# A change to a kernel

A Trainium2 kernel in Tile. Each change is traced through the code before it is run; then its result is given, and at the end why.

## The inputs

From the reference program:

~~~python
D_MODEL = 1024
BATCH = 1
SEQ = 512
DEPTH = 1
A_HEADS = 8
A_GROUPS = 2
A_HPG = A_HEADS // A_GROUPS
HEAD_DIM = 64
A_WIDTH = A_HEADS * HEAD_DIM
KV_WIDTH = A_GROUPS * HEAD_DIM
CMP_BLOCK = 32
CMP_STRIDE = 16
CMP_HIDDEN = 128
SLC_BLOCK = 64
SLC_TOP_N = 16
WINDOW = 512
Q_BLOCK = 128
ROPE_THETA = 10000.0
FORCE_SCORE = 1e30
B_HEADS = 4
B_KDIM = 128
B_VDIM = 128
B_FWIDTH = B_HEADS * B_KDIM
B_WIDTH = B_HEADS * B_VDIM
CHUNK = 64
NORM_EPS = 1e-5
IN_SPLITS = (A_WIDTH,
             6 * KV_WIDTH,
             A_HEADS * 3,
             A_WIDTH,
             B_FWIDTH,
             B_FWIDTH,
             B_WIDTH,
             B_WIDTH,
             D_MODEL,
             D_MODEL)
IN_WIDTH = sum(IN_SPLITS)
SPLIT_POINTS = tuple(int(v) for v in np.cumsum(IN_SPLITS)[:-1])
kernel_name = "nsa_hgrn2_gated_parallel_deepnorm"
_drawn_inputs = setup_inputs
def setup_inputs(seed: int = 0) -> dict:
    key = jax.random.key(seed)
    ks = jax.random.split(key, 20)
    beta = (8 * DEPTH) ** -0.25
    nrm = lambda k, shape, s: jax.random.normal(k, shape, jnp.float32) * s
    return {
        "x": nrm(ks[0], (BATCH, SEQ, D_MODEL), 1.0),
        "w_in": nrm(ks[1], (DEPTH, D_MODEL, IN_WIDTH), D_MODEL ** -0.5),
        "b_in": nrm(ks[2], (DEPTH, IN_WIDTH), 0.01),
        "pe_cmp_k": nrm(ks[3], (DEPTH, CMP_BLOCK, HEAD_DIM), 0.1),
        "w_cmp_k1": nrm(ks[4], (DEPTH, CMP_BLOCK * HEAD_DIM, CMP_HIDDEN), (CMP_BLOCK * HEAD_DIM) ** -0.5),
        "w_cmp_k2": nrm(ks[5], (DEPTH, CMP_HIDDEN, HEAD_DIM), CMP_HIDDEN ** -0.5),
        "pe_cmp_v": nrm(ks[6], (DEPTH, CMP_BLOCK, HEAD_DIM), 0.1),
        "w_cmp_v1": nrm(ks[7], (DEPTH, CMP_BLOCK * HEAD_DIM, CMP_HIDDEN), (CMP_BLOCK * HEAD_DIM) ** -0.5),
        "w_cmp_v2": nrm(ks[8], (DEPTH, CMP_HIDDEN, HEAD_DIM), CMP_HIDDEN ** -0.5),
        "hgrn_lb_logits": nrm(ks[9], (DEPTH + 1, B_FWIDTH), 0.1),
        "hgrn_norm_g": 1.0 + nrm(ks[10], (DEPTH, B_WIDTH), 0.01),
        "w_branch_a": nrm(ks[11], (DEPTH, A_WIDTH, D_MODEL), beta * A_WIDTH ** -0.5),
        "w_branch_b": nrm(ks[12], (DEPTH, B_WIDTH, D_MODEL), beta * B_WIDTH ** -0.5),
        "w_out": nrm(ks[13], (DEPTH, D_MODEL, D_MODEL), beta * D_MODEL ** -0.5),
        "ln_g": 1.0 + nrm(ks[14], (DEPTH, D_MODEL), 0.01),
        "ln_b": nrm(ks[15], (DEPTH, D_MODEL), 0.01),
    }
def setup_inputs(seed=0):
    import zlib
    import numpy as np
    out = dict(_drawn_inputs(seed))
    spreads = {}
    factors = {'b_in': 8.0,
     'pe_cmp_k': 8.0,
     'w_cmp_k1': 8.0,
     'w_cmp_k2': 8.0,
     'pe_cmp_v': 8.0,
     'w_cmp_v1': 5.123,
     'w_cmp_v2': 4.009,
     'hgrn_lb_logits': 8.0,
     'hgrn_norm_g': 8.0,
     'w_branch_a': 2.974,
     'ln_g': 5.75,
     'ln_b': 5.727}
    for name, (base, spread) in spreads.items():
        noise = np.random.default_rng([zlib.crc32(name.encode()), seed]).standard_normal(out[name].shape)
        drawn = base * np.exp(spread * noise) if base else spread * noise
        out[name] = __import__('jax').numpy.asarray(drawn.astype(out[name].dtype))
    for name, factor in factors.items():
        out[name] = (out[name] * factor).astype(out[name].dtype)
    return out
~~~

## The kernel

This version passes the check below.

~~~python
from contextlib import ExitStack
import numpy as np
import concourse.bass as bass
import concourse.tile as tile
from concourse import mybir
from concourse._compat import with_exitstack
F32 = mybir.dt.float32
F32R = mybir.dt.float32r
I32 = mybir.dt.int32
AF = mybir.ActivationFunctionType
ALU = mybir.AluOpType
AX = mybir.AxisListType
S = 512
DM = 1024
P = 128
KT = DM // P
NEG = -1.0e30
ALPHA = 2.0 ** 0.25
EPS = 1e-5
C_Q, C_KV, C_G, C_ZA, C_QB, C_F, C_I, C_ZB, C_GA, C_GB = (
    0, 512, 1280, 1304, 1816, 2328, 2840, 3352, 3864, 4888)
C_END = 5912
_COLS = {"kcmp": C_KV, "vcmp": C_KV + 128, "kslc": C_KV + 256, "v0": C_KV + 384,
         "kwin": C_KV + 512, "v1": C_KV + 640}
for _n, _c, _k in (("qb", C_QB, 4), ("q", C_Q, 4), ("zb", C_ZB, 4), ("za", C_ZA, 4),
                   ("ga", C_GA, 8), ("gb", C_GB, 8)):
    _COLS.update({"%s%d" % (_n, _i): _c + 128 * _i for _i in range(_k)})
SEQ = "kcmp vcmp kslc kwin q0 q1 v zb0 q2 zb1 q3 zb2 zb3 za0 za1 za2 za3".split()
M_TILES = ("qb0 qb1 qb2 qb3 " + " ".join(SEQ).replace(" v ", " v0 v1 ") + " "
           "ga0 gb0 ga1 gb1 ga2 gb2 ga3 gb3 ga4 gb4 ga5 gb5 ga6 gb6 ga7 gb7").split()
M_INDEX = {n: i for i, n in enumerate(M_TILES)}
NB = 4 + len(M_TILES)
NV, PV = 256 + 24, 320
BRANCH = [("b", 0), ("b", 2), ("b", 4), ("a", 0), ("a", 2), ("b", 6), ("a", 4), ("a", 6)]
def _columns(name):
    c = np.arange(_COLS[name], _COLS[name] + 128)
    if name[0] == "q" and name[1] != "b" or name[:2] == "za":
        c = _COLS[name[:-1] + "0"] + 64 * int(name[-1]) + np.r_[0:64, 256:320]
    return c
O_LB = NB
O_NG = O_LB + 8
O_PEK = O_NG + 4
O_PEV = O_PEK + 16
O_END = O_PEV + 16
K_ID, K_TRI, K_CM, K_RV, K_SM, K_COS, K_SIN, K_MASK, K_END = (
    0, 128, 256, 384, 388, 900, 1412, 1924, 2436)
D = dict(h0=8, h2=4, h3=6, h4=2, h5=8, h6=5, n0=3, n1=2, n2=10, c0=1, c1=6, c2=7, c3=7,
         r0=5, p0=5, p1=13, a0=1, a1=3, a2=1, a3=1, a4=1, a5=1, s0=14, s1=21, s2=0, s3=3)
class _Weave:
    def __init__(self):
        self.now, self.runs = 0, []
    def start(self, chain, delay=0):
        self.runs.append([chain, self.now + delay])
    def tick(self):
        for run in list(self.runs):
            if run[1] <= self.now:
                wait = next(run[0], None)
                if wait is None:
                    self.runs.remove(run)
                else:
                    run[1] = self.now + wait
        self.now += 1
    def drain(self):
        while self.runs:
            self.tick()
@with_exitstack
def layer_kernel(ctx: ExitStack, tc: tile.TileContext, xT, xn, w0, wi, wf, wv, small, brow, consts,
                 w1, w2, wbr, wout, lng, lnb, out):
    nc = tc.nc
    V, A, G = nc.vector, nc.scalar, nc.gpsimd
    class T:
        @staticmethod
        def matmul(*a, **k):
            return tc.keep_in_program_order(nc.tensor.matmul(*a, **k))
        @staticmethod
        def transpose(*a, **k):
            return tc.keep_in_program_order(nc.tensor.transpose(*a, **k))
    def dma(o, i):
        tc.keep_in_program_order(nc.sync.dma_start(o, i))
    cst = ctx.enter_context(tc.tile_pool(name="cst", bufs=1))
    strm = ctx.enter_context(tc.tile_pool(name="strm", bufs=3))
    t2 = ctx.enter_context(tc.tile_pool(name="t2", bufs=67))
    sm = ctx.enter_context(tc.tile_pool(name="sm", bufs=8))
    pa = ctx.enter_context(tc.tile_pool(name="pa", bufs=2, space=bass.MemoryType.PSUM))
    pss = ctx.enter_context(tc.tile_pool(name="pss", bufs=2, space=bass.MemoryType.PSUM))
    pst = ctx.enter_context(tc.tile_pool(name="pst", bufs=2, space=bass.MemoryType.PSUM))
    pso = ctx.enter_context(tc.tile_pool(name="pso", bufs=2, space=bass.MemoryType.PSUM))
    def T2(n=512, dt=F32):
        return t2.tile([P, n], dt, name="t2", tag="t2")
    def SM(n, name):
        return sm.tile([P, n], F32, name="sm_" + name, tag="sm")
    def PA():
        return pa.tile([P, 512], F32, name="pa", tag="pa")
    def PS():
        return pss.tile([P, 512], F32, name="pss", tag="pss")
    def PT():
        return pst.tile([P, 512], F32, name="pst", tag="pst")
    def PO():
        return pso.tile([P, 512], F32, name="pso", tag="pso")
    def dma_act(o, i):
        tc.keep_in_program_order(A.dma_start(o, i))
    def act_set(name):
        return tc.keep_in_program_order(A.preload_act_table_set(name)).ins
    def split2(src, dst_hi, dst_lo):
        A.copy(dst_hi, src)
        V.tensor_tensor(dst_lo, src, dst_hi.bitcast(F32), ALU.subtract)
    first = T2(), T2()
    halves = slice(0, 256), slice(256, 512)
    for n in halves:
        dma(first[0][:, n], xT[:, 0, n])
        dma_act(first[1][:, n], w0[0][:, n])
    act_set("sigmoid_and_others")
    zero = T2(128)
    V.memset(zero, 0.0)
    warm = PO()
    for _ in range(7):
        T.matmul(warm[:, 0:128], zero, zero, start=True, stop=True)
    sml = cst.tile([P, O_END], F32, name="sml")
    con = cst.tile([P, K_SM], F32, name="con")
    xh, xl = [], []
    fps = [PO(), PO(), PS(), PS()]
    for kt in range(KT):
        xr, wr = first if kt == 0 else (T2(), T2())
        if kt:
            dma(xr, xT[:, kt])
            dma(wr, w0[kt])
        if kt == 4:
            dma(sml, small)
        h, l, wh, wl = T2(dt=F32R), T2(dt=F32R), T2(dt=F32R), T2(dt=F32R)
        xh.append(h)
        xl.append(l)
        if kt == 0:
            for n in halves:
                A.copy(h[:, n], xr[:, n])
                tc.keep_in_program_order(V.tensor_copy(wh[:, n], wr[:, n]))
                tc.keep_in_program_order(V.tensor_tensor(l[:, n], xr[:, n], h[:, n].bitcast(F32), ALU.subtract))
                tc.keep_in_program_order(V.tensor_tensor(wl[:, n], wr[:, n], wh[:, n].bitcast(F32), ALU.subtract))
            for i, j in ((0, 0), (1, 0), (0, 1), (1, 1)):
                for a, b in ((wh, h), (wh, l), (wl, h)):
                    for m in (2 * j, 2 * j + 1):
                        T.matmul(fps[m][:, halves[i]], a[:, 128 * m:128 * m + 128], b[:, halves[i]],
                                 start=i == 0 and a is wh and b is h, stop=False)
            continue
        A.copy(h, xr)
        V.tensor_copy(wh, wr)
        V.tensor_tensor(l, xr, h.bitcast(F32), ALU.subtract)
        V.tensor_tensor(wl, wr, wh.bitcast(F32), ALU.subtract)
        for a, b in ((wh, h), (wh, l), (wl, h)):
            for m in range(4):
                T.matmul(fps[m], a[:, 128 * m:128 * m + 128], b, start=False,
                         stop=kt == KT - 1 and a is wl)
    order = M_TILES + ["br%s%d" % b for b in BRANCH]
    raws, parts = {}, {}
    def load(i):
        if i < len(order) and i not in raws:
            raws[i] = strm.tile([P, 1024], F32, name="wraw", tag="wraw")
            dma(raws[i], wf[i] if i < len(M_TILES) else wbr[i - len(M_TILES)])
    def split(i):
        if i < len(order) and i not in parts:
            hi = strm.tile([P, 1024], F32R, name="whi", tag="whi")
            lo = strm.tile([P, 1024], F32R, name="wlo", tag="wlo")
            split2(raws[i], hi, lo)
            parts[i] = hi, lo
    for i in range(3):
        load(i)
    smask, cosT, sinT, amask = [T2() for _ in range(4)]
    dma(con, consts[:, 0:K_SM])
    for i, t in enumerate((smask, cosT, sinT, amask)):
        dma(t, consts[:, K_SM + 512 * i:K_SM + 512 * i + 512])
    ident = con[:, K_ID:K_ID + 128]
    tri = con[:, K_TRI:K_TRI + 128].bitcast(I32)
    cmask = con[:, K_CM:K_CM + 128].rearrange("p (i n) -> p i n", n=32)
    rvalid = con[:, K_RV:K_RV + 4]
    def bias(m):
        return sml[:, m:m + 1]
    ones = cst.tile([P, 32], F32, name="ones")
    G.memset(ones, 1.0 / 128.0)
    hbias = cst.tile([P, NB], F32, name="hbias")
    epst = cst.tile([P, 1], F32, name="epst")
    G.memset(epst, EPS)
    V.tensor_scalar(hbias, sml[:, 0:NB], 0.5, None, ALU.mult)
    attn_sb = [T2() for _ in range(4)]
    for t in attn_sb:
        G.memset(t, 0.0)
    kcB = cst.tile([P, 64], F32, name="kcB")
    vv = cst.tile([P, 4, 2, 256], F32R, name="vv")
    asum = cst.tile([P, 4, 512], F32, name="asum")
    vcB = cst.tile([P, 4, 128], F32, name="vcB")
    G.memset(kcB, 0.0)
    G.memset(vcB, 0.0)
    split(0)
    sig_f = []
    for m in range(4):
        s = T2()
        A.activation(s, fps[m], AF.Sigmoid, bias=bias(m))
        sig_f.append(s)
    split(1)
    weave = _Weave()
    def proj(name):
        i = M_INDEX[name]
        load(i + 3)
        split(i + 2)
        hi, lo = parts[i]
        ps = PA()
        for kt in range(KT):
            if kt % 2 == 0:
                weave.tick()
            c = slice(128 * kt, 128 * kt + 128)
            T.matmul(ps, hi[:, c], xh[kt], start=kt == 0, stop=False)
            T.matmul(ps, hi[:, c], xl[kt], start=False, stop=False)
            T.matmul(ps, lo[:, c], xh[kt], start=False, stop=kt == KT - 1)
        return ps, 4 + i
    def proj_i(tt):
        c = slice(128 * tt, 128 * tt + 128)
        ps = PA()
        for kt in range(KT):
            if kt % 2 == 0:
                weave.tick()
            T.matmul(ps, xh[kt][:, c], wis[kt][0], start=kt == 0, stop=False)
            T.matmul(ps, xh[kt][:, c], wis[kt][1], start=False, stop=False)
            T.matmul(ps, xl[kt][:, c], wis[kt][0], start=False, stop=kt == KT - 1)
        v = T2()
        tc.keep_in_program_order(V.tensor_tensor(v, ps, bri, ALU.add))
        vi.append(v)
    vtail = []
    def split_vtail():
        for k in range(2):
            raw, hi, lo = T2(NV), T2(NV, F32R), T2(NV, F32R)
            dma(raw, wv[k])
            split2(raw, hi, lo)
            vtail.append((hi, lo))
    def proj_v():
        i = M_INDEX["v0"]
        load(i + 3)
        split(i + 2)
        load(i + 4)
        for tt in range(4):
            c = slice(128 * tt, 128 * tt + 128)
            ps = PA()
            for kt in range(KT):
                if kt % 4 == 0:
                    weave.tick()
                if kt < 6:
                    n = slice(PV * (kt % 3), PV * (kt % 3) + NV)
                    hi, lo = (t[:, n] for t in parts[i + kt // 3])
                else:
                    hi, lo = vtail[kt - 6]
                T.matmul(ps[:, 0:NV], xh[kt][:, c], hi, start=kt == 0, stop=False)
                T.matmul(ps[:, 0:NV], xh[kt][:, c], lo, start=False, stop=False)
                T.matmul(ps[:, 0:NV], xl[kt][:, c], hi, start=False, stop=kt == KT - 1)
            v = T2(NV)
            tc.keep_in_program_order(V.tensor_tensor(v, ps[:, 0:NV], brv, ALU.add))
            vd = vv[:, tt].rearrange("p b (g c) -> p b g c", c=64)
            v4 = v[:, 0:256].rearrange("p (b g c) -> p b g c", b=2, c=64)
            split2(v4, vd[:, :, 0:4:3], vd[:, :, 1:3])
            G.tensor_copy(gat[:, tt], v[:, 256:NV])
            vts.append(vv[:, tt])
        gates()
        split(i + 3)
    def silu_tile(name):
        ps, m = proj(name)
        s, dst = T2(), T2()
        A.activation(s, ps, AF.Sigmoid, bias=bias(m))
        V.scalar_tensor_tensor(dst, ps, bias(m), s, ALU.add, ALU.mult)
        return dst
    def evac(name):
        ps, m = proj(name)
        r = T2()
        A.activation(r, ps, AF.Identity, bias=bias(m))
        return r
    def chunks(ap):
        return ap.rearrange("p (t c s) -> p t c s", c=2, s=64)
    def transpose4(src, n=4):
        ps = PT()
        for j in range(n):
            T.transpose(ps[:, 128 * j:128 * j + 128], src[:, 128 * j:128 * j + 128], ident)
        return ps
    lbt = cst.tile([P, 8], F32, name="lbt")
    lb, oml = lbt[:, 0:4], lbt[:, 4:8]
    def lower_bounds():
        l0, l1 = sml[:, O_LB:O_LB + 4], sml[:, O_LB + 4:O_LB + 8]
        lmx, lex = SM(4, "lmx"), SM(8, "lex")
        V.tensor_tensor(lmx, l0, l1, ALU.max)
        V.tensor_tensor(lex[:, 0:4], l0, lmx, ALU.subtract)
        V.tensor_tensor(lex[:, 4:8], l1, lmx, ALU.subtract)
        A.activation(lex, lex, AF.Exp)
        V.tensor_tensor(lmx, lex[:, 0:4], lex[:, 4:8], ALU.add)
        V.reciprocal(lmx, lmx)
        V.tensor_tensor(lb, lex[:, 0:4], lmx, ALU.mult)
        V.tensor_scalar(oml, lb, -1.0, 1.0, ALU.mult, ALU.add)
    ob = [None] * 4
    klf, osq, exps, zs = {}, {}, [], {}
    ngh = cst.tile([P, 4], F32, name="ngh")
    V.tensor_scalar(ngh, sml[:, O_NG:O_NG + 4], 0.5, None, ALU.mult)
    def hgrn(h):
        k, lf = klf[h]
        b = T2()
        V.tensor_tensor_scan(b, smask, lf, 0.0, ALU.mult, ALU.add)
        bc, kc, qc = chunks(b), chunks(k), chunks(qs[h])
        bl = bc[:, :, :, 63]
        cm = SM(16, "cm").rearrange("p (w t c) -> p w t c", w=2, c=2)
        V.memset(cm[:, 0, :, 1], 0.0)
        V.tensor_copy(cm[:, 0, :, 0], bl[:, :, 0])
        V.tensor_tensor(cm[:, 1, :, 0], bl[:, :, 0], bl[:, :, 1], ALU.add)
        V.tensor_copy(cm[:, 1, :, 1], bl[:, :, 1])
        eb, e1, e2 = T2(), T2(), T2()
        for w, e in ((1, e2), (0, e1)):
            V.tensor_tensor(chunks(e), cm[:, w].unsqueeze(3).to_broadcast([P, 4, 2, 64]), bc, ALU.subtract)
        yield D["h2"]
        A.activation(e2, e2, AF.Exp)
        A.activation(e1, e1, AF.Exp)
        A.activation(eb, b, AF.Exp)
        ke = T2(256)
        kev = ke.rearrange("p (t s) -> p t s", s=64)
        A.activation(kev, bc[:, :, 0], AF.Exp, scale=-1.0)
        dlab = SM(4, "dlab")
        A.activation(dlab, cm[:, 1, :, 0], AF.Exp)
        V.tensor_tensor(e2, e2, k, ALU.mult)
        yield D["h3"]
        V.tensor_tensor(e1, e1, k, ALU.mult)
        qeM, qeo = T2(), T2(256)
        ebc, qmc = chunks(eb), chunks(qeM)
        qov = qeo.rearrange("p (t s) -> p t s", s=64)
        V.tensor_tensor(qov, qc[:, :, 1], ebc[:, :, 1], ALU.mult)
        V.tensor_tensor(kev, kev, kc[:, :, 0], ALU.mult)
        V.tensor_tensor(qmc[:, :, 0], qc[:, :, 0], ebc[:, :, 0], ALU.mult)
        V.tensor_tensor(qmc[:, :, 1], qov, ebc[:, :, 0, 63:64].to_broadcast([P, 4, 64]), ALU.mult)
        yield D["h4"]
        kMT = T2()
        ps = transpose4(e2, 3)
        A.copy(kMT[:, 0:384], ps[:, 0:384])
        pst_ = PS()
        for t in range(4):
            T.matmul(pst_[0:64, 128 * t:128 * t + 64], ke[:, 64 * t:64 * t + 64],
                     qeM[:, 128 * t:128 * t + 64], start=True, stop=True)
        for t in range(4):
            T.matmul(pst_[:, 128 * t + 64:128 * t + 128], e1[:, 128 * t:128 * t + 128],
                     qeo[:, 64 * t:64 * t + 64], start=True, stop=True)
        at = attn_sb[h]
        V.copy_predicated(at[0:64].rearrange("p (t s) -> p t s", s=128),
                          tri[0:64].unsqueeze(1).to_broadcast([64, 4, 128]),
                          pst_[0:64].rearrange("p (t s) -> p t s", s=128))
        V.copy_predicated(chunks(at[64:128])[:, :, 1],
                          tri[64:128, 64:128].unsqueeze(1).to_broadcast([64, 4, 64]),
                          chunks(pst_[64:128])[:, :, 1])
        yield D["h5"]
        while len(vi) < 4:
            yield 1
        vt = [vi[t][:, 128 * h:128 * h + 128] for t in range(4)]
        pu = PS()
        for t in range(3):
            c = slice(128 * t, 128 * t + 128)
            T.matmul(pu[:, c], kMT[:, c], vt[t], start=True, stop=True)
        st = T2()
        V.tensor_copy(st[:, 0:128], pu[:, 0:128])
        for t in (1, 2):
            c = slice(128 * t, 128 * t + 128)
            V.scalar_tensor_tensor(st[:, c], st[:, 128 * t - 128:128 * t], dlab[:, t:t + 1], pu[:, c],
                                   ALU.mult, ALU.add)
        yield D["h6"]
        po = PO()
        for t in range(4):
            c = slice(128 * t, 128 * t + 128)
            T.matmul(po[:, c], vt[t], at[:, c], start=t == 0, stop=False)
        for t in range(1, 4):
            c = slice(128 * t, 128 * t + 128)
            T.matmul(po[:, c], st[:, 128 * t - 128:128 * t], qeM[:, c], start=False, stop=t == 3)
        o, sq = T2(), T2()
        A.activation(sq, po, AF.Square)
        A.copy(o, po)
        osq[h] = o, sq
    def hgrn_norm():
        while len(osq) < 4:
            yield 1
        yield D["n0"]
        pm = PS()
        for h in range(4):
            T.matmul(pm[32 * h:32 * h + 32], ones, osq[h][1], start=True, stop=True)
        rs = T2()
        V.tensor_scalar(rs, pm, EPS, None, ALU.add)
        yield D["n1"]
        nat = act_set("natural_log_exp_and_others")
        with tc.issue_after(nat):
            A.activation(rs, rs, AF.Ln)
            A.activation(rs, rs, AF.Exp, scale=-0.5)
        exps.append(act_set("exp_and_others"))
        rms = []
        for h in range(4):
            rms.append(T2())
            for b in range(4):
                dma(rms[h][32 * b:32 * b + 32], rs[32 * h:32 * h + 32])
            yield 3
        yield D["n2"] - 9
        for h in range(4):
            while "zb%d" % h not in zs:
                yield 1
            o = osq[h][0]
            G.tensor_tensor(o, o, rms[h], ALU.mult)
            yield 2
            V.scalar_tensor_tensor(o, o, ngh[:, h:h + 1], zs["zb%d" % h], ALU.mult, ALU.mult)
            ob[h] = T2(dt=F32R), T2(dt=F32R)
            split2(o, *ob[h])
            yield 1
    def cmp_hidden(a, de):
        tt = T2()
        for g in range(2):
            for r in range(2):
                dma(tt[64 * r:64 * r + 64, 256 * g:256 * g + 256],
                            de[64 * g:64 * g + 64, 256 * r:256 * r + 256])
        mv = [T2(), T2()]
        mvv = [t.rearrange("p (j g n) -> p j g n", j=8, g=2) for t in mv]
        for t in mvv:
            G.memset(t[:, :, :, 31], 0.0)
        yield D["c0"]
        pe = sml[:, (O_PEK, O_PEV)[a]:(O_PEK, O_PEV)[a] + 16]
        ttv = tt.rearrange("p (g n e) -> p g n e", g=2, e=8)
        for jh in range(2):
            V.tensor_tensor(mvv[jh][:, :, :, 0:31], ttv[:, :, jh:jh + 31].rearrange("p g n e -> p e g n"),
                            pe[:, 8 * jh:8 * jh + 8].unsqueeze(2).unsqueeze(3).to_broadcast([P, 8, 2, 31]),
                            ALU.add)
        mvs[a] = mv
    mvs, ready = [None, None], set()
    def cmp_kv():
        yield D["c1"]
        while None in mvs:
            yield 1
        hp = PS()
        for j in range(16):
            for a in range(2):
                T.matmul(hp[64 * a:64 * a + 64, 0:128], mvs[a][j // 8][:, 64 * (j % 8):64 * (j % 8) + 64],
                         w1s[a][j // 4][:, 128 * (j % 4):128 * (j % 4) + 128], start=j == 0, stop=j == 15)
            if j == 7:
                yield 1
        he, hs = T2(128), T2(128)
        A.activation(he, hp[:, 0:128], AF.Exp, scale=-1.0)
        V.tensor_scalar(he, he, 1.0, None, ALU.add)
        V.reciprocal(he, he)
        V.tensor_tensor(hs, hp[:, 0:128], he, ALU.mult)
        yield D["c2"]
        ps = PT()
        T.transpose(ps[:, 0:128], hs, ident)
        hT = T2()
        V.tensor_copy(hT[:, 0:64], ps[:, 0:64])
        V.tensor_copy(hT[:, 64:320].rearrange("p (g r n) -> p g r n", g=2, r=4),
                      ps[:, 64:128].rearrange("p (g n) -> p g n", g=2).unsqueeze(2).to_broadcast([P, 2, 4, 32]))
        yield D["c3"]
        ps = PT()
        T.matmul(ps[:, 0:64], w2s[:, 0:128], hT[:, 0:64], start=True, stop=False)
        for g in range(2):
            T.matmul(ps[:, 64 + 64 * g:128 + 64 * g], hT[:, 64 + 128 * g:192 + 128 * g], w2s[:, 128:192],
                     start=False, stop=g == 1)
        for g in range(2):
            V.tensor_copy(kcB[64 * g:64 * g + 64, 32 * g:32 * g + 32], ps[64 * g:64 * g + 64, 32 * g:32 * g + 32])
        for g in range(2):
            for m in range(4):
                r = 32 * (2 * (m % 2) + g)
                dst, src = vcB[r:r + 32, m, 64 * g:64 * g + 64], ps[r:r + 32, 64 + 64 * g:128 + 64 * g]
                if m % 2:
                    V.tensor_copy(dst, src)
                else:
                    A.copy(dst, src)
        ready.add("cmp")
    gat = cst.tile([P, 4, 24], F32, name="gat")
    gv = gat.rearrange("p i (h b) -> p i h b", b=3)
    def gates():
        gflat = gat.rearrange("p i c -> p (i c)")
        A.activation(gflat, gflat, AF.Exp, scale=-1.0)
        V.tensor_scalar(gflat, gflat, 1.0, 2.0, ALU.add, ALU.mult)
        V.reciprocal(gflat, gflat)
        V.tensor_tensor(gv[:, :, :, 0], gv[:, :, :, 0], rvalid.unsqueeze(2).to_broadcast([P, 4, 8]), ALU.mult)
        ready.add("gates")
    def rope(raw):
        rot, r = T2(), T2()
        for b in range(4):
            dma(rot[32 * b:32 * b + 32], raw[32 * (b ^ 1):32 * (b ^ 1) + 32])
        V.tensor_tensor(r, raw, cosT, ALU.mult)
        return r, rot
    KH = [cst.tile([P, 2, 512], F32R, name="kh%d" % g) for g in range(2)]
    KL = [cst.tile([P, 2, 512], F32R, name="kl%d" % g) for g in range(2)]
    def keys(br, raw):
        r, rot = rope(raw)
        yield D["r0"]
        V.tensor_tensor(rot, rot, sinT, ALU.mult)
        for g in range(2):
            kd = T2()
            gs = slice(64 * g, 64 * g + 64)
            for b in range(2):
                V.tensor_tensor(kd[64 * b:64 * b + 64], r[gs], rot[gs], ALU.add)
            split2(kd, KH[g][:, br], KL[g][:, br])
            yield 1
        ready.add("keys%d" % br)
    QAB = {}
    def queries(m, q):
        r, rot = rope(q)
        yield D["r0"]
        V.tensor_tensor(rot, rot, sinT, ALU.mult)
        V.tensor_tensor(r, r, rot, ALU.add)
        ta, tb = T2(dt=F32R), T2(dt=F32R)
        for t, a, b in ((ta, 0, 64), (tb, 64, 0)):
            A.copy(t[a:a + 64], r[a:a + 64])
            V.tensor_tensor(t[b:b + 64], r[a:a + 64], t[a:a + 64].bitcast(F32), ALU.subtract)
        QAB[m] = ta, tb
    PTc = {}
    def cmp_probs(c):
        while "cmp" not in ready:
            yield 1
        ps = PS()
        for m in range(2):
            for i in range(4):
                T.matmul(ps[:, 128 * i + 64 * m:128 * i + 64 * m + 64],
                         qraw[2 * c + m][:, 128 * i:128 * i + 128], kcB, start=True, stop=True)
            if m == 0:
                yield 1
        s = T2()
        s4 = s.rearrange("p (i h n) -> p i h n", i=4, n=32)
        s3 = s.rearrange("p (x n) -> p x n", n=32)
        mx = SM(16, "mx")
        V.tensor_tensor(s4, ps.rearrange("p (i h n) -> p i h n", i=4, n=32),
                        cmask.unsqueeze(2).to_broadcast([P, 4, 4, 32]), ALU.add)
        V.tensor_reduce(mx, s3, AX.X, ALU.max)
        V.tensor_tensor(s3, s3, mx.unsqueeze(2).to_broadcast([P, 16, 32]), ALU.subtract)
        A.activation(s, s, AF.Exp, scale=0.125)
        yield D["p0"]
        while "gates" not in ready:
            yield 1
        V.tensor_reduce(mx, s3, AX.X, ALU.add)
        V.reciprocal(mx, mx)
        for m in range(2):
            mxm = mx.rearrange("p (i m g) -> p i m g", i=4, m=2)[:, :, m]
            V.tensor_tensor(mxm, mxm, gv.rearrange("p i (g m) b -> p i g m b", g=2)[:, :, :, 2 * c + m, 0], ALU.mult)
        V.tensor_tensor(s3, s3, mx.unsqueeze(2).to_broadcast([P, 16, 32]), ALU.mult)
        yield D["p1"]
        ps = transpose4(s)
        PTc[c] = T2()
        A.copy(PTc[c], ps)
    units = [(i, brs) for i in range(3, -1, -1) for brs in (((0,), (1,)) if i >= 2 else ((0, 1),))]
    probs, pv_at = {}, [0]
    def attn_scores():
        while not {"keys0", "keys1", "gates"} <= ready or len(QAB) < 4:
            yield 1
        for u, (i, brs) in enumerate(units):
            while u - pv_at[0] > 1:
                yield 1
            n, nb = 128 * (i + 1), len(brs)
            for ab in range(2):
                mn, den = SM(4 * nb, "mn"), SM(4 * nb, "dn")
                ts = []
                for m in range(4):
                    qst = QAB[m][ab][:, 128 * i:128 * i + 128]
                    ps = PS()
                    if nb == 1:
                        dst, kk = ps[:, 0:n], (KH[ab][:, brs[0], 0:n], KL[ab][:, brs[0], 0:n])
                    else:
                        dst = ps[:, 0:2 * n].rearrange("p (b k) -> p b k", b=2)
                        kk = (KH[ab][:, :, 0:n], KL[ab][:, :, 0:n])
                    T.matmul(dst, qst, kk[0], start=True, stop=False)
                    T.matmul(dst, qst, kk[1], start=False, stop=True)
                    p = T2()
                    for x in range(nb):
                        c, k = slice(n * x, n * x + n), slice(nb * m + x, nb * m + x + 1)
                        V.tensor_tensor_reduce(out=p[:, c], in0=ps[:, c], in1=amask[:, 512 - n:512],
                                               op0=ALU.add, op1=ALU.min, scale=-0.125, scalar=3.0e38,
                                               accum_out=mn[:, k])
                        A.activation(p[:, c], p[:, c], AF.Exp, bias=mn[:, k], scale=-1.0, accum_out=den[:, k])
                    ts.append(p)
                    yield 1
                yield D["a0"]
                V.reciprocal(den, den)
                den3 = den.rearrange("p (m b) -> p m b", b=nb)
                V.tensor_tensor(den3, den3, gv[:, i, 4 * ab:4 * ab + 4, 1 + brs[0]:1 + brs[0] + nb], ALU.mult)
                for m in range(4):
                    for x in range(nb):
                        c, k = slice(n * x, n * x + n), slice(nb * m + x, nb * m + x + 1)
                        if m % 2:
                            A.mul(ts[m][:, c], ts[m][:, c], den[:, k])
                        else:
                            V.tensor_scalar(ts[m][:, c], ts[m][:, c], den[:, k], None, ALU.mult)
                probs[u, ab] = ts
    def attn_values():
        while len(PTc) < 2:
            yield 1
        for m in range(4):
            po = PO()
            T.matmul(po, vcB[:, m], PTc[m // 2], start=True, stop=True)
            A.copy(asum[:, m], po)
            yield 1
        acc = None
        for u, (i, brs) in enumerate(units):
            n, last = 128 * (i + 1), None
            while (u, 1) not in probs or len(vts) < 4:
                yield 1
            if brs[0] == 0:
                acc = PO(), PO()
                yield D["a1"]
            def products():
                x, j, pts = last
                for ab in range(2):
                    v = vts[j][:, brs[x], 128 * ab:128 * ab + 128]
                    for k in range(2):
                        T.matmul(acc[ab], v, pts[ab][k], start=brs[x] == 0 and j == 0 and k == 0,
                                 stop=brs[x] == 1 and j == i and k == 1)
            for x in range(len(brs)):
                for j in range(i + 1):
                    pts = []
                    for ab in range(2):
                        ps = PT()
                        for m in range(4):
                            T.transpose(ps[:, 128 * m:128 * m + 128],
                                        probs[u, ab][m][:, n * x + 128 * j:n * x + 128 * j + 128], ident)
                        t = T2(dt=F32R), T2(dt=F32R)
                        split2(ps, *t)
                        pts.append(t)
                        if ab == 0:
                            yield D["a2"]
                    if last:
                        products()
                    last = x, j, pts
                    yield D["a3"]
            pv_at[0] = u + 1
            yield D["a4"]
            products()
            if brs[-1] == 1:
                o = T2()
                for ab in range(2):
                    own, other = slice(64 * ab, 64 * ab + 64), slice(64 - 64 * ab, 128 - 64 * ab)
                    A.copy(o[own], acc[ab][other])
                    V.tensor_tensor(o[own], o[own], acc[ab][own], ALU.add)
                dst = asum[:, :, 128 * i:128 * i + 128]
                G.tensor_tensor(dst, dst, o.rearrange("p (m q) -> p m q", m=4), ALU.add)
        yield D["a5"]
        for m in range(4):
            while "za%d" % m not in zs:
                yield 1
            r = asum[:, m]
            V.tensor_tensor(r, r, zs["za%d" % m], ALU.mult)
            oa[m] = T2(dt=F32R), T2(dt=F32R)
            split2(r, *oa[m])
            yield 1
    oa = [None] * 4
    vi, vts, wis = [], [], []
    bri, brv = T2(), T2(NV)
    dma(bri, brow[:, 0:512].to_broadcast([P, 512]))
    dma(brv, brow[:, 512:512 + NV].to_broadcast([P, NV]))
    qs = []
    for m in range(4):
        for kt in (2 * m, 2 * m + 1):
            raw, hi, lo = T2(), T2(dt=F32R), T2(dt=F32R)
            dma(raw, wi[kt])
            split2(raw, hi, lo)
            wis.append((hi, lo))
        qs.append(silu_tile("qb%d" % m))
    w2s = T2(192)
    w1s = [[T2() for _ in range(4)] for _ in range(2)]
    dma(w2s, w2)
    for a in range(2):
        for j in range(4):
            dma(w1s[a][j], w1[a, :, 512 * j:512 * j + 512])
    nat = act_set("natural_log_exp_and_others")
    with tc.issue_after(nat):
        lower_bounds()
        for h in range(4):
            k, lf = T2(), T2()
            fg = sig_f[h]
            V.tensor_scalar(fg, fg, oml[:, h:h + 1], lb[:, h:h + 1], ALU.mult, ALU.add)
            V.tensor_scalar(k, fg, -1.0, 1.0, ALU.mult, ALU.add)
            A.activation(lf, fg, AF.Ln)
            klf[h] = k, lf
    exps.append(act_set("exp_and_others"))
    def cmp_tile(a, name):
        ps, m = proj(name)
        de = T2()
        A.activation(de.rearrange("p (r u) -> p r u", r=2), ps.rearrange("p (u r) -> p r u", r=2),
                     AF.Identity, bias=bias(m))
        weave.start(cmp_hidden(a, de))
    qraw = []
    def q_tile(m):
        qraw.append(evac("q%d" % m))
        weave.start(queries(m, qraw[m]))
    for t in range(4):
        weave.start(hgrn(t), D["h0"])
        proj_i(t)
    for name in SEQ:
        if name[1:] == "cmp":
            cmp_tile("kv".index(name[0]), name)
            if name[0] == "v":
                weave.start(cmp_kv())
            continue
        if name[0] == "k":
            weave.start(keys(int(name == "kwin"), evac(name)))
            continue
        if name[0] == "q":
            m = int(name[1])
            if m == 0:
                split_vtail()
            q_tile(m)
            if m == 1:
                weave.start(cmp_probs(0), D["s1"])
                weave.start(hgrn_norm(), D["s2"])
            if m == 3:
                weave.start(cmp_probs(1), D["s3"])
                weave.start(attn_scores(), D["s0"])
                weave.start(attn_values())
            continue
        if name == "v":
            proj_v()
            continue
        ps, m = proj(name)
        z, t = T2(), T2()
        A.activation(z, ps, AF.Identity, bias=bias(m))
        with tc.issue_after(exps[-1]):
            A.activation(t, ps, AF.Tanh, bias=hbias[:, m:m + 1], scale=0.5)
        V.scalar_tensor_tensor(z, t, 1.0, z, ALU.add, ALU.mult)
        zs[name] = z
    gm = {}
    for i in range(8):
        for c in "ab":
            name = "g%s%d" % (c, i)
            ps, m = proj(name)
            gm[name] = T2()
            with tc.issue_after(exps[-1]):
                A.activation(gm[name], ps, AF.Tanh, bias=hbias[:, m:m + 1], scale=0.5)
    wo, woraw = [], {}
    lg, lbn = [T2(), T2()], [T2(), T2()]
    def load_out(kt):
        if kt < 8:
            woraw[kt] = [T2(), T2()]
            for hf in range(2):
                dma(woraw[kt][hf], wout[kt, :, 512 * hf:512 * hf + 512])
    def minus_mean(src, scale=1.0):
        s = SM(2, "rsum")
        for hf in range(2):
            A.activation(src[hf], src[hf], AF.Identity, scale=scale, accum_out=s[:, hf:hf + 1])
        nm = SM(1, "nm")
        V.tensor_scalar(nm, s[:, 0:1], s[:, 1:2], -1.0 / DM, ALU.add, ALU.mult)
        return nm
    def split_out(kt):
        hl = [(T2(dt=F32R), T2(dt=F32R)) for _ in range(2)]
        nm = minus_mean(woraw[kt])
        for raw, (hi, lo) in zip(woraw[kt], hl):
            A.activation(hi, raw, AF.Identity, bias=nm)
            V.scalar_tensor_tensor(lo, raw, nm, hi.bitcast(F32), ALU.add, ALU.subtract)
        wo.append(hl)
    y, rb = [], {}
    for n, (mix, m0) in enumerate(BRANCH):
        i = len(M_TILES) + n
        load(i + 3)
        split(i + 2)
        load_out(n)
        hi, lo = parts[i]
        if mix == "a" and m0 == 0:
            weave.drain()
        for m in (m0, m0 + 1):
            ps = (PA, PS)[m % 2]()
            for kt in range(4):
                if kt % 2 == 0:
                    weave.tick()
                o4 = (oa if mix == "a" else ob)[kt]
                c = slice(512 * (m - m0) + 128 * kt, 512 * (m - m0) + 128 * kt + 128)
                T.matmul(ps, hi[:, c], o4[0], start=kt == 0, stop=False)
                T.matmul(ps, hi[:, c], o4[1], start=False, stop=False)
                T.matmul(ps, lo[:, c], o4[0], start=False, stop=kt == 3)
            r = T2()
            V.scalar_tensor_tensor(r, gm["g%s%d" % (mix, m)], 1.0, ps, ALU.add, ALU.mult)
            if mix == "b":
                rb[m] = r
            else:
                V.tensor_tensor(r, r, rb[m], ALU.add)
                hl = T2(dt=F32R), T2(dt=F32R)
                split2(r, *hl)
                y.append(hl)
        if n >= 2:
            split_out(n - 2)
    split_out(6)
    split_out(7)
    for hf in range(2):
        n = slice(512 * hf, 512 * hf + 512)
        dma(lg[hf], lng[:, n].to_broadcast([P, 512]))
        dma(lbn[hf], lnb[:, n].to_broadcast([P, 512]))
    nat = act_set("sqrt_and_others")
    res = [[T2(), T2()] for _ in range(4)]
    for tt in range(4):
        for hf in range(2):
            dma(res[tt][hf], xn[128 * tt:128 * tt + 128, 512 * hf:512 * hf + 512])
        nm = minus_mean(res[tt], ALPHA)
        for hf in range(2):
            A.activation(res[tt][hf], res[tt][hf], AF.Identity, bias=nm)
    for tt in range(4):
        c = slice(128 * tt, 128 * tt + 128)
        last = tt == 3
        cuts = [(0, 0, 512), (1, 0, 256), (1, 256, 512)] if last else [(0, 0, 512), (1, 0, 512)]
        bst = SM(6 * len(cuts), "bst")
        xr = res[tt]
        bank = (PT, PO, PA, PS)[tt]
        pso_ = [bank() for _ in cuts[:2]] + ([PT()] if last else [])
        seq = [(u, kt) for u in range(len(cuts)) for kt in range(8)]
        if tt == 0:
            seq = [(u, kt) for kt in range(8) for u in range(2)]
        for u, kt in seq:
            hf, a, b = cuts[u]
            hi, lo = wo[kt][hf]
            ps = pso_[u][:, 0:b - a]
            T.matmul(ps, y[kt][0][:, c], hi[:, a:b], start=kt == 0, stop=False)
            T.matmul(ps, y[kt][0][:, c], lo[:, a:b], start=False, stop=False)
            T.matmul(ps, y[kt][1][:, c], hi[:, a:b], start=False, stop=kt == 7)
            if kt == 7:
                V.scalar_tensor_tensor(xr[hf][:, a:b], ps, 0.5, xr[hf][:, a:b], ALU.mult, ALU.add)
                V.bn_stats(bst[:, 6 * u:6 * u + 6], xr[hf][:, a:b])
                if not (last and u == 2):
                    V.tensor_tensor(xr[hf][:, a:b], xr[hf][:, a:b], lg[hf][:, a:b], ALU.mult)
        ag = SM(2, "ag")
        V.bn_aggr(ag, bst[:, 0:6 * len(cuts)])
        rs = SM(1, "rs")
        with tc.issue_after(nat):
            A.activation(rs, ag[:, 1:2], AF.Sqrt, bias=epst)
        V.reciprocal(rs, rs)
        if last:
            V.tensor_tensor(xr[hf][:, a:b], xr[hf][:, a:b], lg[hf][:, a:b], ALU.mult)
        for hf in range(2):
            V.scalar_tensor_tensor(xr[hf], xr[hf], rs[:, 0:1], lbn[hf], ALU.mult, ALU.add)
            dma(out[c, 512 * hf:512 * hf + 512], xr[hf])
def _constants():
    c = np.zeros((128, K_END), np.float32)
    p = np.arange(128)
    c[:, K_ID:K_ID + 128] = np.eye(128)
    c[:, K_TRI:K_TRI + 128] = p[:, None] <= p[None, :]
    n = np.arange(32)
    for i in range(4):
        t = 128 * i + p
        c[:, K_CM + 32 * i:K_CM + 32 * i + 32] = np.where(
            (16 * n[None, :] + 31 <= t[:, None]) & (n[None, :] < 31), 0.0, NEG)
        c[:, K_RV + i] = t >= 31
    c[:, K_SM:K_SM + 512] = np.arange(512) % 64 != 0
    inv = (np.float32(10000.0) ** (-np.arange(0, 64, 2, dtype=np.float32) / np.float32(64))).astype(np.float32)
    ang = np.arange(512, dtype=np.float32)[None, :] * inv[p % 32][:, None]
    c[:, K_COS:K_COS + 512] = np.cos(ang)
    c[:, K_SIN:K_SIN + 512] = np.sin(ang) * np.where(p % 64 < 32, -1.0, 1.0)[:, None]
    c[:, K_MASK + 384:K_MASK + 512] = np.where(p[None, :] <= p[:, None], 0.0, NEG)
    return c
def kernel(**inputs):
    import concourse.bacc as _bacc
    from concourse.bass_utils import run_bass_kernel_spmd as _run
    a = {k: np.asarray(v) for k, v in inputs.items()}
    x, w, b = a["x"][0], a["w_in"][0], a["b_in"][0]
    f32 = np.float32
    xT = np.ascontiguousarray(x.T.reshape(8, 128, 512).transpose(1, 0, 2))
    w0 = np.ascontiguousarray(w[:, C_F:C_F + 512].reshape(8, 128, 512))
    wi = np.ascontiguousarray(w[:, C_I:C_I + 512].reshape(8, 128, 512))
    wf = np.zeros((len(M_TILES), 128, 8, 128), f32)
    small = np.zeros((128, O_END), f32)
    for m in range(4):
        small[:, m] = b[C_F + 128 * m:C_F + 128 * m + 128]
    for m, name in enumerate(M_TILES):
        c = _columns(name)
        wf[m] = w[:, c].reshape(8, 128, 128).transpose(1, 0, 2)
        small[:, 4 + m] = b[c]
    cv = np.r_[C_KV + 384:C_KV + 512, C_KV + 640:C_KV + 768, C_G:C_G + 24]
    wv = w[:, cv].reshape(8, 128, NV)
    for j in range(2):
        t = wf[M_INDEX["v%d" % j]].reshape(128, 1024)
        for k in range(3):
            t[:, PV * k:PV * k + NV] = wv[3 * j + k]
    brow = np.concatenate([b[C_I:C_I + 512], b[cv]])[None]
    lbl = a["hgrn_lb_logits"]
    for r in range(2):
        small[:, O_LB + 4 * r:O_LB + 4 * r + 4] = lbl[r].reshape(4, 128).T
    small[:, O_NG:O_NG + 4] = a["hgrn_norm_g"][0].reshape(4, 128).T
    for o, n in ((O_PEK, "pe_cmp_k"), (O_PEV, "pe_cmp_v")):
        small[:, o:o + 16] = a[n][0].reshape(16, 128).T
    w1 = np.stack([a[n][0].reshape(16, 128, 128).transpose(1, 0, 2).reshape(128, 2048)
                   for n in ("w_cmp_k1", "w_cmp_v1")])
    w2 = np.concatenate([a["w_cmp_k2"][0], a["w_cmp_k2"][0], a["w_cmp_v2"][0]], axis=1)
    wb = np.stack([a["w_branch_a"][0].reshape(2, 4, 64, 1024).transpose(1, 0, 2, 3).reshape(512, 1024),
                   a["w_branch_b"][0]]).reshape(2, 4, 128, 8, 128)
    wbr = np.stack([np.concatenate([wb["ab".index(c), :, :, m + j].transpose(1, 0, 2).reshape(128, 512)
                                    for j in range(2)], axis=1) for c, m in BRANCH])
    arrays_in = dict(
        xT=xT, xn=x, w0=w0, wi=wi,
        wf=wf.reshape(len(M_TILES), 128, 1024), wv=wv[6:], small=small, brow=brow, consts=_constants(),
        w1=w1, w2=w2, wbr=wbr, wout=a["w_out"][0].reshape(8, 128, 1024),
        lng=a["ln_g"][0:1], lnb=a["ln_b"][0:1])
    nc = _bacc.Bacc("TRN2", target_bir_lowering=False, num_devices=1)
    arrays, args = {}, []
    for name, v in arrays_in.items():
        v = np.ascontiguousarray(v)
        arrays["in_%s_dram" % name] = v
        args.append(nc.dram_tensor("in_%s_dram" % name, v.shape, mybir.dt.from_np(v.dtype),
                                   kind="ExternalInput").ap())
    args.append(nc.dram_tensor("out_0_dram", (S, DM), F32, kind="ExternalOutput").ap())
    with tile.TileContext(nc) as tc:
        layer_kernel(tc, *args)
    r = _run(nc, [arrays], core_ids=[0])
    return r.results[0]["out_0_dram"].reshape(1, S, DM)
~~~

## The check

Each version is built for the chip and then run in the instruction-level simulator with its race detector on. The run must end, and the outputs must be finite and agree with the reference within bounds. A version can fail by a data race, a semaphore race, a deadlock, NaN or inf, wrong values, a read of memory that it has not written, or a refusal by the build. The simulator fills memory that was never written with NaN and refuses most reads of bytes that still belong to an earlier tile. Tile gives a tile its slot at its first write; tiles of one tag take their slots in the order in which the code first writes them, while other ready work may be reordered; a deadlock over slots is found when the kernel is built.

## Change 1, to the kernel above

~~~diff
--- before.py
+++ after.py
@@ -43,9 +43,9 @@
 O_PEV = O_PEK + 16
 O_END = O_PEV + 16
 K_ID, K_TRI, K_CM, K_RV, K_SM, K_COS, K_SIN, K_MASK, K_END = (
-    0, 128, 256, 384, 388, 900, 1412, 1924, 2436)
+    0, 128, 384, 512, 516, 1028, 1540, 2052, 2564)
 D = dict(h0=8, h2=4, h3=6, h4=2, h5=8, h6=5, n0=3, n1=2, n2=10, c0=1, c1=6, c2=7, c3=7,
-         r0=5, p0=5, p1=13, a0=1, a1=3, a2=1, a3=1, a4=1, a5=1, s0=14, s1=21, s2=0, s3=3)
+         r0=5, p0=5, p1=13, b0=1, a0=1, a1=3, a2=1, a3=1, a4=1, a5=1, s0=14, s1=21, s2=0, s3=3)
 class _Weave:
     def __init__(self):
         self.now, self.runs = 0, []
@@ -168,7 +168,7 @@
     for i, t in enumerate((smask, cosT, sinT, amask)):
         dma(t, consts[:, K_SM + 512 * i:K_SM + 512 * i + 512])
     ident = con[:, K_ID:K_ID + 128]
-    tri = con[:, K_TRI:K_TRI + 128].bitcast(I32)
+    tri = con[:, K_TRI:K_TRI + 256].bitcast(I32).rearrange("p (v s) -> p v s", v=2)
     cmask = con[:, K_CM:K_CM + 128].rearrange("p (i n) -> p i n", n=32)
     rvalid = con[:, K_RV:K_RV + 4]
     def bias(m):
@@ -220,7 +220,11 @@
             T.matmul(ps, xh[kt][:, c], wis[kt][1], start=False, stop=False)
             T.matmul(ps, xl[kt][:, c], wis[kt][0], start=False, stop=kt == KT - 1)
         v = T2()
-        tc.keep_in_program_order(V.tensor_tensor(v, ps, bri, ALU.add))
+        if tt % 2:
+            for a, b in ((0, 64), (64, 0)):
+                tc.keep_in_program_order(V.tensor_tensor(v[a:a + 64], ps[b:b + 64], bri[b:b + 64], ALU.add))
+        else:
+            tc.keep_in_program_order(V.tensor_tensor(v, ps, bri, ALU.add))
         vi.append(v)
     vtail = []
     def split_vtail():
@@ -267,6 +271,12 @@
         ps, m = proj(name)
         r = T2()
         A.activation(r, ps, AF.Identity, bias=bias(m))
+        return r
+    def decayed(e, k):
+        r = T2()
+        for v in range(2):
+            rv, ev, kv = (t.rearrange("p (u v c s) -> p v u c s", u=2, v=2, c=2)[:, v] for t in (r, e, k))
+            V.tensor_tensor(rv[:, :, ::-1] if v else rv, ev, kv, ALU.mult)
         return r
     def chunks(ap):
         return ap.rearrange("p (t c s) -> p t c s", c=2, s=64)
@@ -315,9 +325,9 @@
         A.activation(kev, bc[:, :, 0], AF.Exp, scale=-1.0)
         dlab = SM(4, "dlab")
         A.activation(dlab, cm[:, 1, :, 0], AF.Exp)
-        V.tensor_tensor(e2, e2, k, ALU.mult)
+        k2 = decayed(e2, k)
         yield D["h3"]
-        V.tensor_tensor(e1, e1, k, ALU.mult)
+        k1 = decayed(e1, k)
         qeM, qeo = T2(), T2(256)
         ebc, qmc = chunks(eb), chunks(qeM)
         qov = qeo.rearrange("p (t s) -> p t s", s=64)
@@ -327,22 +337,19 @@
         V.tensor_tensor(qmc[:, :, 1], qov, ebc[:, :, 0, 63:64].to_broadcast([P, 4, 64]), ALU.mult)
         yield D["h4"]
         kMT = T2()
-        ps = transpose4(e2, 3)
+        ps = transpose4(k2, 3)
         A.copy(kMT[:, 0:384], ps[:, 0:384])
         pst_ = PS()
+        for u in range(2):
+            T.matmul(chunks(pst_)[:, 2 * u:2 * u + 2, 0], ke[:, 128 * u:128 * u + 128],
+                     qmc[:, 2 * u:2 * u + 2, 0], start=True, stop=True)
         for t in range(4):
-            T.matmul(pst_[0:64, 128 * t:128 * t + 64], ke[:, 64 * t:64 * t + 64],
-                     qeM[:, 128 * t:128 * t + 64], start=True, stop=True)
-        for t in range(4):
-            T.matmul(pst_[:, 128 * t + 64:128 * t + 128], e1[:, 128 * t:128 * t + 128],
+            T.matmul(pst_[:, 128 * t + 64:128 * t + 128], k1[:, 128 * t:128 * t + 128],
                      qeo[:, 64 * t:64 * t + 64], start=True, stop=True)
         at = attn_sb[h]
-        V.copy_predicated(at[0:64].rearrange("p (t s) -> p t s", s=128),
-                          tri[0:64].unsqueeze(1).to_broadcast([64, 4, 128]),
-                          pst_[0:64].rearrange("p (t s) -> p t s", s=128))
-        V.copy_predicated(chunks(at[64:128])[:, :, 1],
-                          tri[64:128, 64:128].unsqueeze(1).to_broadcast([64, 4, 64]),
-                          chunks(pst_[64:128])[:, :, 1])
+        V.copy_predicated(at.rearrange("p (u v s) -> p u v s", u=2, v=2),
+                          tri.unsqueeze(1).to_broadcast([P, 2, 2, 128]),
+                          pst_.rearrange("p (u v s) -> p u v s", u=2, v=2))
         yield D["h5"]
         while len(vi) < 4:
             yield 1
@@ -419,7 +426,7 @@
                             pe[:, 8 * jh:8 * jh + 8].unsqueeze(2).unsqueeze(3).to_broadcast([P, 8, 2, 31]),
                             ALU.add)
         mvs[a] = mv
-    mvs, ready = [None, None], set()
+    mvs, ready, vcp = [None, None], set(), []
     def cmp_kv():
         yield D["c1"]
         while None in mvs:
@@ -460,6 +467,9 @@
                 else:
                     A.copy(dst, src)
         ready.add("cmp")
+        yield 2
+        vcp.extend((T2(dt=F32R), T2(dt=F32R)))
+        split2(vcB.rearrange("p m d -> p (m d)"), *vcp)
     gat = cst.tile([P, 4, 24], F32, name="gat")
     gv = gat.rearrange("p i (h b) -> p i h b", b=3)
     def gates():
@@ -531,8 +541,8 @@
         V.tensor_tensor(s3, s3, mx.unsqueeze(2).to_broadcast([P, 16, 32]), ALU.mult)
         yield D["p1"]
         ps = transpose4(s)
-        PTc[c] = T2()
-        A.copy(PTc[c], ps)
+        PTc[c] = T2(dt=F32R), T2(dt=F32R)
+        split2(ps, *PTc[c])
     units = [(i, brs) for i in range(3, -1, -1) for brs in (((0,), (1,)) if i >= 2 else ((0, 1),))]
     probs, pv_at = {}, [0]
     def attn_scores():
@@ -579,9 +589,13 @@
     def attn_values():
         while len(PTc) < 2:
             yield 1
+        yield D["b0"]
         for m in range(4):
             po = PO()
-            T.matmul(po, vcB[:, m], PTc[m // 2], start=True, stop=True)
+            hi, lo = (t[:, 128 * m:128 * m + 128] for t in vcp)
+            T.matmul(po, hi, PTc[m // 2][0], start=True, stop=False)
+            T.matmul(po, hi, PTc[m // 2][1], start=False, stop=False)
+            T.matmul(po, lo, PTc[m // 2][0], start=False, stop=True)
             A.copy(asum[:, m], po)
             yield 1
         acc = None
@@ -822,7 +836,9 @@
     c = np.zeros((128, K_END), np.float32)
     p = np.arange(128)
     c[:, K_ID:K_ID + 128] = np.eye(128)
-    c[:, K_TRI:K_TRI + 128] = p[:, None] <= p[None, :]
+    for v in range(2):
+        key = p ^ 64 if v else p
+        c[:, K_TRI + 128 * v:K_TRI + 128 * v + 128] = key[:, None] <= p[None, :]
     n = np.arange(32)
     for i in range(4):
         t = 128 * i + p
~~~

### Trace

1. The diff in order:
 - Constants: the `K_TRI` block grows from 128 to 256 columns. Everything after it moves by 128, so `con` goes from 388 to 516 columns.
 - `D` gains `b0`.
 - `tri` becomes a [P,2,128] view.
 - `proj_i` writes odd tiles with partition halves exchanged, reading `ps` (tag pa) and `bri`.
 - New `decayed` takes one t2 tile per call.
 - `hgrn` uses `k2` and `k1` in place of in-place products. It has two 128-wide score matmuls in place of four 64-wide ones, and one `copy_predicated`.
 - `vcp` takes two t2 tiles, and `PTc[c]` becomes a pair.
 - `attn_values` waits `D["b0"]` and runs three F32R matmuls per `m`.
 - `_constants` fills two masks.

2. Constant offsets. `K_TRI:K_TRI+256` is 128:384, and `K_CM`=384 with four blocks of 32 ends at 512. `K_RV` covers 512:516, and `K_SM`=516. The four 512-column loads start at 516, 1028, 1540 and 2052, which are `K_SM`, `K_COS`, `K_SIN` and `K_MASK`; the end is 2564. `_constants` uses the same names. The layout agrees.

3. Do the merged score matmuls put keys where the mask expects them? For u=0, `ke[:, 0:128]` holds chunk-0 keys of tile 0 in columns 0-63 and of tile 1 in 64-127. Output partitions 0-63 are therefore tile 0 keys and 64-127 tile 1 keys. Output columns are queries 0-63 of tiles 0 and 1, at bank columns 0-63 and 128-191. With v=0, `key = p` accepts p<=s<64. With v=1, `key = p ^ 64` turns p=64..127 into 0..63, and p<64 into 64..127, rejected for s<64. The cross blocks are thus masked. u=1 behaves alike with tiles 2 and 3.

4. Second half of each tile: `k1[:, 128*t:...]` against `qeo`. For odd t, `decayed` writes `rv[:, :, ::-1]`, so chunk 1 of `e*k` lands in columns 0-63. Output partitions 0-63 then carry keys 64-127, and `p ^ 64` gives the right comparison for s in 64..127. Partitions 64-127 carry keys 0-63, all accepted. For even t nothing is exchanged. The reversed slice is a step of -1 block in an inner dimension. The Trainium skill's rule of one row per step concerns only dim 0, so the hardware form is expressible; whether the slicing syntax accepts it is not printed.

5. Are the values matched? `vi[1]` and `vi[3]` have v[0:64]=ps[64:128] and v[64:128]=ps[0:64]. In `po`, `vt[t]` and `at[:, c]` contract over partitions in the same exchanged order. In `pu`, `kMT` comes from transposing `k2`, whose tile 1 columns were exchanged, against `vt[1]`, also exchanged. Tiles 0 and 2 are plain on both sides. The sums are preserved.

6. The vector operands `ps[b:b+64]` and `bri[b:b+64]` are one PSUM and one SBUF input. The hang rule concerns two SBUF inputs in different quadrants, so it does not apply.

7. Is any byte of `pst_` unread-before-write? Columns 0-63 of each tile are written on all 128 partitions by the u matmuls, and 64-127 by the t matmuls. All 512 columns are covered. Each matmul has `start=True`, but no group is continued after another start, so clearing the bits destroys no sum (the Trainium skill's PSUM page: bits are cleared, not data). `at` was memset to 0 in full, so masked positions stay zero.

8. Magnitude: unused cross products pair exp(-b) of one tile with exp(b)<=1 of another. The former code already formed exp(-b) against early queries of the same chunk, and b is reset every 64 steps. With the drawn inputs the exponent is some tens, so the products are finite.

9. `vcp`: `attn_values` reads it after `len(PTc)` is 2. `cmp_probs` needs "cmp" in `ready`, then 5 and 13 ticks, while `cmp_kv` fills `vcp` 2 ticks after "cmp". It is filled first. `vcB` is memset in full and then partly overwritten, so the split reads written bytes. Slices of 128 of `vcp` match `m`. The three products hi·hi, hi·lo and lo·hi accumulate in one bank with start only on the first. This is correct.

10. Slots: t2 has 67 buffers. `k1` and `k2` add two per head, `vcp` adds two and `PTc` two. In-place `e1` and `e2` release early, after `decayed`. Pressure rises by a few slots; a cycle cannot be ruled in or out without a full lifetime count.

11. SBUF bytes per partition, since the pools are near the limit.
 - t2: 67*2048 = 137216.
 - strm: three tags * 3 * 4096 = 36864.
 - sm: widest is `bst` at 18 columns, 72 bytes, padded to 96, times 8 = 768.
 - cst needs `NB`: M_TILES is 4+18+16=38, so `NB`=42 and `O_END`=86. Padded to 32 bytes: sml 352, con 516*4=2064 to 2080, ones 128, hbias 192, epst 32, kcB 256, vv 8192, asum 8192, vcB 2048, lbt 32, ngh 32, gat 384, KH and KL 16384. The sum is 38304.
 
 Total: 137216+36864+768+38304 = 213152.

12. The Trainium skill's SBUF page gives 224 KiB active less 16 KiB descriptor scratch, about 208 KiB, or 212992 bytes. The new total is 160 bytes over. Before the change `con` was 1552, padded to 1568, so the total was 212640, with 352 bytes to spare; that is consistent with the passing build. The change adds 512 bytes and `bufs=67` was not lowered.

13. How firm is this? Without any padding, cst is 38212 and sm 576, giving 212868, which would fit by 124 bytes. The result thus turns on 32-byte padding per tile, which is the documented allocation unit for SBUF tiles. Small builder constants would only add to the total.

14. Weighing: the arithmetic of exchanged halves, masks and splits holds throughout. The first obstacle is space: 512 more bytes in `con` against 352 spare. That would be met at build time, ahead of any slot cycle or value check. The forecast is a refusal for lack of SBUF space. The residual doubt is the exact padding and limit; if it does fit, the riskiest access is `rv[:, :, ::-1]`, and the matching `key = p ^ 64` closes it.

Verdict before the run: the build refuses it (chance of passing: 31 in 100).

### Result

The version was refused by the build.

~~~text
ValueError: Not enough space for pool "sm" with 0.75 kb per partition, max_allocated=0 in MemoryType.SB. There was 0.4375 kb per partition left
  Pool allocated at kernel.py:83
  line 906, in kernel: layer_kernel(tc, *args)
~~~

## Trying a fix

Step 12 found it: pool "sm" asks 0.75 kb, 768 bytes, and 0.4375 kb, 448, is left, so 320 are missing after the 512 added to `con`. The masks serve only `hgrn`; `asum`, still unused then, can hold them.

~~~diff
--- before.py
+++ after.py
@@ -44,5 +44,5 @@
 O_END = O_PEV + 16
 K_ID, K_TRI, K_CM, K_RV, K_SM, K_COS, K_SIN, K_MASK, K_END = (
-    0, 128, 384, 512, 516, 1028, 1540, 2052, 2564)
+    0, 2308, 128, 256, 260, 772, 1284, 1796, 2564)
 D = dict(h0=8, h2=4, h3=6, h4=2, h5=8, h6=5, n0=3, n1=2, n2=10, c0=1, c1=6, c2=7, c3=7,
          r0=5, p0=5, p1=13, b0=1, a0=1, a1=3, a2=1, a3=1, a4=1, a5=1, s0=14, s1=21, s2=0, s3=3)
@@ -169,5 +169,4 @@
         dma(t, consts[:, K_SM + 512 * i:K_SM + 512 * i + 512])
     ident = con[:, K_ID:K_ID + 128]
-    tri = con[:, K_TRI:K_TRI + 256].bitcast(I32).rearrange("p (v s) -> p v s", v=2)
     cmask = con[:, K_CM:K_CM + 128].rearrange("p (i n) -> p i n", n=32)
     rvalid = con[:, K_RV:K_RV + 4]
@@ -186,4 +185,6 @@
     vv = cst.tile([P, 4, 2, 256], F32R, name="vv")
     asum = cst.tile([P, 4, 512], F32, name="asum")
+    dma(asum[:, 0, 0:256], consts[:, K_TRI:K_TRI + 256])
+    tri = asum[:, 0, 0:256].bitcast(I32).rearrange("p (v s) -> p v s", v=2)
     vcB = cst.tile([P, 4, 128], F32, name="vcB")
     G.memset(kcB, 0.0)
~~~

`con` falls from 516 to 260 columns, 1024 bytes less, so 1472 bytes face the 768 of "sm". Every `copy_predicated` is written before `attn_values` first copies into `asum`, and Tile orders that overwrite after the mask reads. The masks now load separately from consts columns 2308 to 2563. The remaining risk is what the refusal hid: a cycle over the 67 t2 slots, or the reversed slice in `decayed`. Passing is somewhat likelier than failing. Chance of passing: 66 in 100.

The patched version passed the check.

The run confirms that `con` at 260 columns lets "sm" fit and that the masks can sit in `asum`; the patched version was not run on a chip. It cures the space fault for the check and keeps the whole change. What it adds is a dependency: the first copy into `asum` waits for the last `copy_predicated`. The slot cycle and the reversed slice named in the forecast did not stop it.

## Why change 1 failed

All SBUF pools that are open at the same time must fit in a partition together; the message shows that rule. Step 12 took about 208 KiB, 212992 bytes, as the limit. The padded sum and the message together imply 212832 bytes, 160 below 212992, and the printed code does not explain those 160. Before the change, the smaller `con` kept the total within that lower limit.

On a chip. The build refuses this version, so no program exists and nothing reaches a chip.

The trace in hindsight. The forecast was right. Steps 11 and 12 decided it: the `cst` sum of 38304 and the 768 of `sm` hold. Step 12, "The new total is 160 bytes over": the message gives 320. Its "352 bytes to spare" before the change was 192, and step 14 repeats the 352. Step 13, "The result thus turns on 32-byte padding": without padding `cst` shrinks by 92 and 540 would be left, still under the 576 that `sm` would need. Step 8's "some tens" was a guess. Step 10 left the slots uncounted and step 4 left the reversed slice open; the patched version, with the same slice and the same 67 slots, settles both for the check.

To carry over. When any tile or pool in SBUF grows in a kernel whose pools nearly fill the partition, add up every pool open at the same time in padded bytes, and treat a spare of a few hundred bytes below the approximate 208 KiB as unproven.
